# A change to a kernel

A Trainium2 kernel in raw Bass. Each change is traced through the code before it is run; then its result is given, and at the end why.

## The inputs

From the reference program:

~~~python
D_MODEL = 1024
BATCH = 1
SEQ = 256
DEPTH = 2
EPS = 1e-6
ROPE_THETA = 10000.0
D_FF = 2816
CONV_K = 4
BLOCK = 128
D_MIX = 2 * D_MODEL
SSD_WIDTH = D_MIX // 2
SSD_HEAD_DIM = 64
SSD_HEADS = SSD_WIDTH // SSD_HEAD_DIM
SSD_GROUPS = 2
SSD_STATE = 128
SSD_CONV_DIM = SSD_WIDTH + 2 * SSD_GROUPS * SSD_STATE
SSD_CHUNK = 128
ML_WIDTH = D_MIX - SSD_WIDTH
ML_HEADS = 4
ML_V_DIM = ML_WIDTH // ML_HEADS
ML_QK_DIM = ML_V_DIM // 2
ML_CHUNK = 128
HY_SPLITS = (SSD_WIDTH, SSD_CONV_DIM, SSD_HEADS, ML_HEADS * ML_QK_DIM, ML_HEADS * ML_QK_DIM,
             ML_WIDTH, ML_WIDTH, ML_HEADS, ML_HEADS)
HY_IN = sum(HY_SPLITS)
ATT_HEAD_DIM = 64
ATT_HEADS = D_MODEL // ATT_HEAD_DIM
IDX_HEADS = ATT_HEADS // 2
IDX_DIM = ATT_HEAD_DIM
TOPK_MAX = 256
SA_SPLITS = (ATT_HEADS * ATT_HEAD_DIM, ATT_HEAD_DIM, ATT_HEAD_DIM, IDX_HEADS * IDX_DIM, IDX_DIM, IDX_HEADS)
SA_IN = sum(SA_SPLITS)
N_EVEN = (DEPTH + 1) // 2
N_ODD = DEPTH // 2
GRID_W = 64
NA_HEADS = 8
NA_HEAD_DIM = 64
def setup_inputs(seed=0):
    out = dict(first_inputs(seed))
    for name, value in second_inputs(seed + 1).items():
        if name != "x":
            out[name + "_2"] = value
    return out
def setup_inputs(seed=0):
    import zlib
    import numpy as np
    out = dict(_drawn_inputs(seed))
    spreads = {}
    factors = {'hy_conv_b': 2.89,
     'hy_d_skip': 3.611,
     'hy_igate_bias': 64.0,
     'hy_mlstm_norm': 3.438,
     'sa_q_norm': 8.0,
     'sa_k_norm': 8.0,
     'na_q_norm_2': 8.0,
     'na_k_norm_2': 8.0,
     'na_rpb_2': 5.971,
     'gla_gf_up_2': 2.669,
     'gla_gf_bias_2': 22.546,
     'gla_gb_bias_2': 43.04,
     'gla_out_norm_2': 3.886,
     'mla_cq_norm_2': 8.0,
     'mla_ckv_norm_2': 8.0,
     'mla_q_norm_2': 8.0,
     'mla_k_norm_2': 8.0,
     'ffn2_norm_2': 2.696,
     'gla_gb_up_2': 8.0}
    for name, (base, spread) in spreads.items():
        noise = np.random.default_rng([zlib.crc32(name.encode()), seed]).standard_normal(out[name].shape)
        drawn = base * np.exp(spread * noise) if base else spread * noise
        out[name] = __import__('jax').numpy.asarray(drawn.astype(out[name].dtype))
    for name, factor in factors.items():
        out[name] = (out[name] * factor).astype(out[name].dtype)
    return out
~~~

## The kernel

This version passes the check below. Parts that the changes do not touch are left out, as marked.

~~~python
from contextlib import ExitStack
import concourse.bass as bass
import numpy as np
from concourse import mybir
F32 = mybir.dt.float32
F32R = mybir.dt.float32r
BF16 = mybir.dt.bfloat16
I32 = mybir.dt.int32
ALU = mybir.AluOpType
ACT = mybir.ActivationFunctionType
AX = mybir.AxisListType
P = 128
S = 256
TT = S // P
D = 1024
KD = D // P
# ... lines 17 to 21 left out
SLOTS = 4
LEAD = 3
SLOT = 2048
COLS = 256
# ... lines 26 to 60 left out
MLA_H, MLA_NOPE, MLA_R, MLA_DV = 4, 128, 64, 128
# ... lines 62 to 72 left out
N_GA, N_GB = 96, 94
# ... lines 74 to 89 left out
def constants():
# ... lines 91 to 104 left out
    half = MLA_R // 2
# ... lines 106 to 115 left out
    def __call__(self, sem, n=1):
# ... lines 117 to 132 left out
        self.see, self.banks, self.piece = Tally(), Banks(), 0
# ... lines 134 to 139 left out
def two_blocks(nc, A, out):
    with ExitStack() as ctx:
        def sb(name, shape, dt=F32, where=ctx):
            return where.enter_context(nc.sbuf_tensor(name, shape, dt))
        def sem(name):
            return ctx.enter_context(nc.semaphore(name))
        xT = sb("xT", [P, KD, S])
        hT = sb("hT", [P, 2, KD, S], F32R)
# ... lines 148 to 161 left out
        gain = sb("gain", [P, N_GA + N_GB])
# ... lines 163 to 165 left out
        zeros = sb("zeros", [P, P], BF16)
# ... lines 167 to 170 left out
        squares = sb("squares", [P, 2048])
# ... lines 172 to 181 left out
        x_tok = squares[:, :].rearrange("p (a d) -> p a d", a=TT)
        gdec = sb("gdec", [P, 2, 2, 4])
        heads4 = sb("heads4", [ML_H, 1])
        acc = ctx.enter_context(nc.psum_tensor("acc", [P, 4, 512], F32))
        bank = ctx.enter_context(nc.psum_tensor("bank", [P, 4, 512], F32))
# ... lines 187 to 193 left out
        ctx.enter_context(nc.sbuf_tensor("later_room", [P, TT * SSD_W + ML_H * S], F32))
# ... lines 195 to 231 left out
        with ExitStack() as m:
# ... lines 233 to 280 left out
            g_raw = acc[:, 2:4, :].rearrange("p d (a n) -> p d a n", a=TT)
            ke = mix[:, 0, :].rearrange("p (d a n) -> p d a n", d=2, a=TT)
            gst = soft[:, :, :, :].rearrange("p n a s -> p (n a s)").rearrange("p (d j n v) -> p d j n v", d=2, j=2, n=3)
            am = squares[:, 0:512].rearrange("p (d a n) -> p d a n", d=2, a=TT)
            glT = mix[0:16, 1, 0:512].rearrange("p (d s) -> p d s", d=2)
            gl_rows = mix[0:17, 1, 0:512].rearrange("p (d s) -> p d s", d=2)
            gqT, gkT = (squares[:, n:n + 512].rearrange("p (j s) -> p j s", j=2) for n in (1024, 1536))
            a_in = squares[:, 1024:2048].rearrange("p (h a n) -> p h a n", h=GLA_H, a=TT)
        raw_in = [sem(f"raw_in{i}") for i in range(SLOTS)]
        hi_ready, lo_ready = sem("hi_ready"), sem("lo_ready")
        flip_hi = sem("flip_hi")
        full = [sem(f"bank_full{i}") for i in range(4)]
# ... lines 293 to 298 stand in the diff
        sa_flip, sa_flipped, sa_value = sem("sa_flip_full"), sem("sa_flipped"), sem("sa_value_full")
        sa_out_hi, sa_out_lo = sem("sa_out_hi"), sem("sa_out_lo")
        sa_mask, sa_diag_made, sa_summed = sem("sa_mask_ready"), sem("sa_diag_made"), sem("sa_index_summed")
# ... lines 302 to 325 left out
        acc_full, acc_taken = sem("acc_full"), sem("acc_taken")
        x_ready, hT_hi, hT_ready = sem("x_ready"), sem("hT_hi"), sem("hT_ready")
        x_squares, sums_ready, sums_full = sem("x_squares"), sem("sums_ready"), sem("sums_full")
# ... lines 329 to 346 left out
        steps = {n: sem(f"{n}_step") for n in ("pe", "act", "dve", "pool", "sp")}
# ... lines 348 to 359 left out
        def acc_pair(b):
            return acc[:, b, :].rearrange("p (k s) -> p k s", k=2)
# ... lines 362 to 376 left out
        def load(t, src):
# ... lines 378 to 382 left out
            t.e.dma_start(dst, src).then_inc(raw_in[n % SLOTS], 16)
# ... lines 384 to 391 left out
        def split_hi(t, n):
            if n < len(PIECES):
                size = PIECES[n]
                t.e.wait_ge(raw_in[n % SLOTS], 16 * (n // SLOTS + 1))
                t.e.activation(part_hi[:, n % SLOTS, 0:size], raw[:, n % SLOTS, 0:size], ACT.Copy).then_inc(hi_ready, 1)
        def split_lo(t, n):
            if n < len(PIECES):
                size = PIECES[n]
                t.e.wait_ge(hi_ready, n + 1)
                t.e.tensor_tensor(part_lo[:, n % SLOTS, 0:size], raw[:, n % SLOTS, 0:size],
                                  part_hi[:, n % SLOTS, 0:size].bitcast(F32), ALU.subtract).then_inc(lo_ready, 1)
# ... lines 403 to 405 left out
        def next_lo(t):
            t.piece += 1
            split_lo(t, t.piece - 1 + LEAD)
        def through(t):
            return SLOTS + t.piece
        def arrived(t):
            n = t.piece
            t.piece += 1
            t.e.wait_ge(lo_ready, n + 1)
            return n % SLOTS
        def slot_cols(s, part, w=COLS):
            return parts[part][:, s, 0:KD * w].rearrange("p (k c) -> p k c", k=KD)
        def slot_rows(s, part, n=D):
            return parts[part][:, s, 0:2 * n].rearrange("p (k c) -> p k c", k=2)
        PASSES = ((0, 0), (0, 1), (1, 0))
# ... lines 421 to 428 stand in the diff
        def split_hi_opening(t, g):
            t.e.wait_ge(raw_in[0] if g else first_raw, 16)
            t.e.activation(opening_half(part_hi, g), opening_half(raw, g), ACT.Copy).then_inc(hi_ready if g else first_hi, 1)
        def split_lo_opening(t, g):
            t.e.wait_ge(hi_ready if g else first_hi, 1)
            t.e.tensor_tensor(opening_half(part_lo, g), opening_half(raw, g), opening_half(part_hi, g).bitcast(F32),
                              ALU.subtract).then_inc(lo_ready if g else first_lo, 1)
        def ffn_sync(t, wg, wu, wd):
# ... lines 437 to 440 left out
            if t.piece == 1:
                t.e.wait_ge(x_in[1], 16)
# ... lines 443 to 450 left out
        def up_banks(c, which):
            return (acc if c % 2 else bank)[:, 2 * which:2 * which + 2, :]
        def high_of(banks):
            return banks[:, :, 0:S]
        def low_of(banks):
# ... lines 456 to 465 stand in the diff
                        mm = pe.matmul(tiles[:, f, :].rearrange("p (h s) -> p h s", h=2),
                                       slot_cols(s, 0)[:, k, f * P:(f + 1) * P], hT[:, :, k, :], start=(first and k == 0),
                                       stop=(not first and k == KD - 1), skip_group_check=True)
                return mm
            def narrow(first):
                for f in range(2):
                    for k in range(KD):
                        mm = pe.matmul(tiles[:, f, 0:S], slot_cols(s, 1)[:, k, f * P:(f + 1) * P], hT[:, 0, k, :],
                                       start=(first and k == 0), stop=(not first and k == KD - 1), skip_group_check=True)
                return mm
            if narrow_first:
                narrow(True)
                mm = wide(False)
            else:
                wide(True)
                if between:
                    between()
                mm = narrow(False)
            mm.then_inc(piece_done, 1)
        def ffn_up_first(t, s, hi_k, both_k):
            pe = t.e
            def narrow(f, ks):
                for k in ks:
                    if f == 0:
                        hi_k(k)
                    pe.matmul(up_banks(0, 0)[:, f, 0:S], slot_cols(s, 1)[:, k, f * P:(f + 1) * P], hT[:, 0, k, :],
                              start=(k == 0), stop=False, skip_group_check=True)
            def both(f, ks):
                for k in ks:
                    if f == 0:
                        both_k(k)
                    mm = pe.matmul(up_banks(0, 0)[:, f, :].rearrange("p (h s) -> p h s", h=2),
                                   slot_cols(s, 0)[:, k, f * P:(f + 1) * P], hT[:, :, k, :], start=False,
                                   stop=(k == KD - 1), skip_group_check=True)
# ... lines 500 to 507 left out
                    mm = both(f, (k,))
            mm.then_inc(piece_done, 1)
        def ffn_up_opening(t, hi_k, both_k):
# ... lines 511 to 532 stand in the diff
                mm = pe.matmul(acc[:, d // 2, (d % 2) * S:(d % 2 + 1) * S], rows_hl(w)[:, d * P:(d + 1) * P], moving(g),
                               start=(first and d % 2 == 0 and g + w == 0), stop=(last and g == 1),
                               skip_group_check=True)
            return mm
        def ffn_down(t, b, s, k0, k1, split_end):
            pe = t.e
            tiles = down_banks(b)
            narrow_first = (3 * b + k0 // 8) % 2 == 0
            def wide(f, first):
                for k in range(k0, k1):
                    mm = pe.matmul(tiles[:, f, :].rearrange("p (h s) -> p h s", h=2),
                                   slot_cols(s, 0)[:, k - k0, f * P:(f + 1) * P], ff[:, :, k, :], start=(first and k == 0),
                                   stop=(not first and k == FF_K - 1), skip_group_check=True)
                return mm
            def narrow(f, first):
                for k in range(k0, k1):
                    mm = pe.matmul(tiles[:, f, 0:S], slot_cols(s, 1)[:, k - k0, f * P:(f + 1) * P], ff[:, 0, k, :],
                                   start=(first and k == 0), stop=(not first and k == FF_K - 1), skip_group_check=True)
# ... lines 551 to 556 left out
            elif narrow_first:
# ... lines 558 to 567 left out
        def ffn_tensor(t, k):
            pe = t.e
            all_taken(t)
            if k == 0:
# ... lines 572 to 581 stand in the diff
                    if c == 1 and which == 1:
                        pe.wait_ge(up_out, done + 1)
                        if k == 0:
                            flip_gains_tensor(t)
                        root_row_tensor(t, bank[:, 3, :])
                    if c > 1:
                        pe.wait_ge(up_out if which else gate_out, done + c - 1)
                    if c == 2 and which == 1:
                        pe.wait_ge(root_row_ready, t.roots)
                    ffn_up(t, c, s, which)
            last_of_acc, last_of_bank = done + CHUNKS - 1, done + CHUNKS
            room = ((gate_out, last_of_acc), (gate_out, last_of_bank), (up_out, last_of_bank), (up_out, last_of_acc))
            for b in range(4):
                for j, (k0, k1) in enumerate(DOWN_KS):
                    s = arrived(t)
# ... lines 597 to 604 left out
        def out_flip_tensor(t, b):
            pe = t.e
            for k in range(2):
                if b == 3 and k == 0:
                    pe.wait_ge(first_ready, 8)
                else:
                    pe.wait_ge(x_ready, 4 * STAGES + b + 1)
# ... lines 612 to 616 left out
        def ffn_scalar(t, k):
            act = t.e
            p = t.piece
            for c in range(CHUNKS):
                n = CHUNKS * k + c
                v = silu_gate[:, c % 2, :]
                act.wait_ge(piece_done, SLOTS + p + 2 * c + 1)
# ... lines 624 to 627 left out
                act.activation(low_rows[:, 0, :, :], low_of(up_banks(c, 0)), ACT.Copy).then_inc(gate_low, 1)
# ... lines 629 to 632 left out
                act.wait_ge(piece_done, SLOTS + p + 2 * c + 2)
                if c:
                    act.wait_ge(up_out, n)
                act.activation(low_rows[:, 1, :, :], low_of(up_banks(c, 1)), ACT.Copy).then_inc(up_low, 1)
# ... lines 637 to 651 left out
        def ffn_down_scalar(t, at):
            act = t.e
            def high(k):
                act.activation(hT[:, 0, k, :], xT[:, k, :], ACT.Copy, scale=gain[:, at + k:at + k + 1]).then_inc(hT_hi, 1)
            def low_out(f0, f1):
                act.activation(down_rows[:, f0:f1, :], low_of(down_banks(b))[:, f0:f1, :], ACT.Copy).then_inc(down_low, 1)
            for b in range(4):
# ... lines 659 to 662 left out
                if b < 3:
                    act.wait_ge(piece_done, SLOTS + t.piece + 1)
                    low_out(0, 2)
                    next_hi(t)
                    act.wait_ge(x_ready, t.see(x_ready))
# ... lines 668 to 670 left out
                else:
                    act.wait_ge(first_ready, t.see(first_ready))
                    if at is not None:
                        high(2 * b)
                    act.wait_ge(x_ready, t.see(x_ready))
                    if at is not None:
                        high(2 * b + 1)
                if at is not None:
                    act.activation(square_rows[:, b, :, :], xT[:, 2 * b:2 * b + 2, :], ACT.Square).then_inc(x_squares, 1)
            next_hi(t)
            if at is None:
                x_out_scalar(t, 3)
        def x_out_scalar(t, b):
            for n, w in ((0, P), (1, P)) if b == 3 else ((0, S),):
                c = b * S + n * P
                t.e.wait_ge(out_full, b + 1 + n)
                t.e.activation(x_tok[:, :, c:c + w], down_banks(b)[:, n, 0:TT * w].rearrange("p (a c) -> p a c", a=TT),
                               ACT.Copy).then_inc(x_token, 1)
        def ffn_vector(t, k):
            dve = t.e
            p = t.piece
            for c in range(CHUNKS):
                n = CHUNKS * k + c
                v = silu_gate[:, c % 2, :].rearrange("p (f s) -> p f s", f=2)
# ... lines 695 to 701 stand in the diff
                    dve.wait_ge(gate_out, n + 1)
                    dve.tensor_tensor(v, v, root_rows(2), ALU.mult).then_inc(gate_scaled, 1)
                    next_lo(t)
# ... lines 705 to 710 stand in the diff
                    dve.wait_ge(gate_out, n + 1)
                    dve.tensor_tensor(v, v, root_rows(2), ALU.mult).then_inc(gate_scaled, 1)
                dve.wait_ge(up_out, n + 1)
# ... lines 714 to 720 left out
                dve.tensor_tensor(ff[:, 1, 2 * c:2 * c + 2, :], v, ff[:, 0, 2 * c:2 * c + 2, :].bitcast(F32), ALU.subtract)\
# ... lines 722 to 724 left out
        def ffn_down_vector(t, at):
            dve = t.e
            def added(k0, k1, sig):
                v, f0, f1 = xT[:, k0:k1, :], k0 % 2, k0 % 2 + k1 - k0
# ... lines 729 to 740 left out
            def low(k):
                dve.wait_ge(hT_hi, t.see(hT_hi))
                dve.scalar_tensor_tensor(hT[:, 1, k, :], xT[:, k, :], gain[:, at + k:at + k + 1],
                                         hT[:, 0, k, :].bitcast(F32), ALU.mult, ALU.subtract).then_inc(hT_ready, 1)
            for b in range(4):
                next_lo(t)
                next_lo(t)
                if b < 3:
                    dve.wait_ge(piece_done, SLOTS + t.piece + 1)
# ... lines 750 to 754 left out
                else:
# ... lines 756 to 759 left out
                    dve.wait_ge(piece_done, SLOTS + t.piece + 1)
# ... lines 761 to 763 left out
                if at is not None:
                    dve.wait_ge(x_squares, t.see(x_squares))
# ... lines 766 to 768 left out
            if at is not None:
                dve.tensor_tensor(sums[:, :], squares[:, 0:S], squares[:, S:2 * S], ALU.add).then_inc(sums_ready, 1)
            next_lo(t)
        def acc_is_free(t):
            t.e.wait_ge(acc_taken, 4 * t.acc_uses)
            t.e.wait_ge(root_row_ready, t.roots)
            t.acc_uses += 1
        def hT_waits(t):
            n, m = t.see(hT_ready, KD) - KD, t.see(hT_hi, KD) - KD
            return lambda k: t.e.wait_ge(hT_hi, m + k + 1), lambda k: t.e.wait_ge(hT_ready, n + k + 1)
        def root_col_tensor(t, out):
            pe = t.e
            pe.wait_ge(sums_ready, t.see(sums_ready))
            for a in range(TT):
                mm = pe.matmul(out[:, a:a + 1], sums[:, a * P:(a + 1) * P], one_col[:, :], start=True, stop=True)
            mm.then_inc(sums_full, 1)
# ... lines 785 to 792 left out
        def pre_scalar(t, at):
            act = t.e
            for b in range(4):
                act.wait_ge(x_ready, t.see(x_ready))
                for k in (2 * b, 2 * b + 1):
                    act.activation(hT[:, 0, k, :], xT[:, k, :], ACT.Copy, scale=gain[:, at + k:at + k + 1])\
                        .then_inc(hT_hi, 1)
            act.activation(squares[:, :], xT[:, :, :].rearrange("p k s -> p (k s)"), ACT.Square).then_inc(x_squares, 1)
            if t.piece:
                next_hi(t)
        def root_row_scalar(t):
            act = t.e
            act.wait_ge(root_row_full, t.see(root_row_full))
            act.activation(root_row[:, :], acc[:, 1, 0:S], ACT.Copy).then_inc(root_row_ready, 1)
            act.wait_ge(root_row_ready, t.see(root_row_ready))
        def acc_filled(t, b, all_told=False):
            if b < 3 or all_told:
                t.e.wait_ge(acc_full, t.see(acc_full))
            else:
                t.e.wait_ge(piece_done, SLOTS + t.piece + 2)
        def add_vector(t, b, scale):
            dve = t.e
            acc_filled(t, b, scale is None)
            v = xT[:, 2 * b:2 * b + 2, :]
            if scale is None:
                ins = dve.tensor_copy(v, acc_pair(b))
            else:
                ins = dve.scalar_tensor_tensor(v, acc_pair(b), scale, v, ALU.mult, ALU.add)
            ins.then_inc(x_ready, 1)
            dve.wait_ge(x_ready, t.see(x_ready))
            dve.sem_inc(acc_taken, 1)
            t.see(acc_taken)
        def pre_vector(t, at, scale):
# ... lines 826 to 828 left out
            def low(b):
                dve.wait_ge(hT_hi, t.see(hT_hi, 2))
                for k in (2 * b, 2 * b + 1):
                    dve.scalar_tensor_tensor(hT[:, 1, k, :], xT[:, k, :], gain[:, at + k:at + k + 1],
                                             hT[:, 0, k, :].bitcast(F32), ALU.mult, ALU.subtract).then_inc(hT_ready, 1)
# ... lines 834 to 841 left out
        def sums_vector(t):
            dve = t.e
            dve.wait_ge(x_squares, t.see(x_squares))
            for n in (1024, 512):
                t.link(dve.tensor_tensor(squares[:, 0:n], squares[:, 0:n], squares[:, n:2 * n], ALU.add))
            dve.tensor_tensor(sums[:, :], squares[:, 0:S], squares[:, S:2 * S], ALU.add).then_inc(sums_ready, 1)
        def root_col_vector(t, out):
            dve = t.e
            dve.wait_ge(sums_full, t.see(sums_full))
            t.link(dve.tensor_copy(stat[:, 0, 0:TT], out[:, 0:TT]))
            y, w = root_vector(t, stat[:, 0, 0:TT], D, last_factor=True)
            dve.tensor_tensor(root_col[:, :], y, w, ALU.mult).then_inc(root_col_ready, 1)
        def rms_scalar(t, src, n, d):
# ... lines 855 to 861 left out
            act.activation(sq, src, ACT.Square).then_inc(squares_ready, 1)
# ... lines 863 to 885 left out
        def squares_wanted(t):
            t.e.sem_inc(norm_src, 1)
# ... lines 888 to 919 left out
        def flip_out(t, dst, n, scale, rows_out, mine):
            for k0 in range(0, n, 2):
# ... lines 922 to 925 left out
                ks = range(k0, min(k0 + 2, n))
# ... lines 927 to 938 left out
        def flip_scalar(t, dst, n, scale=None, rows_out=P):
# ... lines 940 to 946 left out
        def flip_alone_vector(t, n):
            t.e.sem_inc(flip_src, 1)
            for k0 in range(0, n, 2):
                t.banks.take()
        def flip_vector(t, dst, n, scale=None, rows_out=P):
            t.e.sem_inc(flip_src, 1)
# ... lines 953 to 955 left out
        def split_flip_scalar(t, dst, n, scale=None):
# ... lines 957 to 964 left out
        def split_flip_vector(t, dst, n, scale=None, signal=True):
            if signal:
                t.e.sem_inc(flip_src, 1)
# ... lines 968 to 1035 left out
        def pair_scalar(t, pair, dst, done, func=ACT.Copy, scale=root_col):
            for a in range(TT):
                if a == 0:
                    t.e.wait_ge(full[pair[0]], t.banks.filled[pair[0]])
                else:
                    t.e.wait_ge(piece_done, SLOTS + done)
# ... lines 1042 to 1059 left out
        def project_rows_vector(t, dsts, scale=1.0):
# ... lines 1061 to 1067 left out
        def down_tensor(t, actT, n, hT_k=None):
            pe = t.e
            acc_is_free(t)
            for k0 in range(0, n, 2):
                s = arrived(t)
                for d in range(KD):
# ... lines 1074 to 1078 left out
                    if k0 == n - 2 and d in (1, 3, 5):
                        mm.then_inc(acc_full, 1)
# ... lines 1081 to 1109 left out
        def out_piece(t, actT, k0, first=False, last=False):
            pe = t.e
            s = arrived(t)
            for d in range(KD):
# ... lines 1114 to 1116 left out
                if last and d in (1, 3, 5):
                    mm.then_inc(acc_full, 1)
            mm.then_inc(piece_done, 1)
        def hybrid_tensor(t):
# ... lines 1121 to 1125 left out
            hi_k, low_k = hT_waits(t)
# ... lines 1127 to 1183 left out
            def spread(n, h):
# ... lines 1185 to 1188 left out
                pe.matmul(bank_of(b).rearrange("p (k n) -> p k n", k=4), hy_ident[:, :], masks, start=False, stop=True,
                          skip_group_check=True).then_inc(full[b], 1)
# ... lines 1191 to 1318 left out
        def hybrid_scalar(t):
# ... lines 1320 to 1345 left out
            def v_out(dst):
                b = t.banks.take(by_piece=True)
                act.wait_ge(piece_done, SLOTS + t.piece + 1)
# ... lines 1349 to 1459 left out
        def hybrid_vector(t):
# ... lines 1461 to 1475 left out
            def xbc_out(i, b, piece):
                dve.wait_ge(piece_done, SLOTS + piece)
# ... lines 1478 to 1480 left out
                dve.sem_inc(hy_rows_in, 1)
# ... lines 1482 to 1544 left out
            dve.sem_inc(hy_decay_in, 1)
# ... lines 1546 to 1660 left out
            dve.sem_inc(hy_roots, 1)
# ... lines 1662 to 1725 left out
        def out_row_first(t):
            pe = t.e
            s = t.piece % SLOTS
            pe.wait_ge(hi_ready, t.piece + 1)
# ... lines 1730 to 1743 left out
        def out_rows_tail(t):
# ... lines 1745 to 1747 left out
            for d, k in order:
# ... lines 1749 to 1751 left out
                if k == 7 and d in (1, 3, 5):
                    mm.then_inc(acc_full, 1)
            mm.then_inc(piece_done, 1)
        def sparse_tensor(t):
# ... lines 1756 to 1775 left out
            pe.wait_ge(acc_taken, 4 * t.acc_uses)
# ... lines 1777 to 1876 left out
        def flip_scaled_scalar(t, dst, n, scale=1.0):
# ... lines 1878 to 1884 left out
        def sparse_scalar(t):
# ... lines 1886 to 1890 left out
            def out_of(j, b=None):
# ... lines 1892 to 1894 left out
                act.wait_ge(piece_done, SLOTS + n0 + j + 1)
# ... lines 1896 to 1913 left out
            act.activation(squares[:, 1024:1024 + TT * 64].rearrange("p (a d) -> p a d", a=TT), sa[:, :, SA_K:SA_K + 64],
                           ACT.Square).then_inc(squares_ready, 1)
# ... lines 1916 to 1934 left out
            def root_of(half):
                v, w = stat[:, 1, 16 * half:16 * half + 16], stat[:, 3, 16 * half:16 * half + 16]
                act.wait_ge(sa_mean, half + 1)
                t.link(act.activation(w, v, ACT.Ln))
                t.link(act.activation(v, w, ACT.Exp, scale=-0.5))
                act.activation(stat[:, 2, 16 * half:16 * half + 16], v, ACT.Copy, scale=-1.0).then_inc(sa_root, 1)
# ... lines 1941 to 1967 left out
            for j in range(1, SA_H // 2 + 2):
# ... lines 1969 to 1978 left out
                if j > 1:
                    act.wait_ge(sa_value, j - 1)
                    act.activation(hT[:, 0, j - 2, :], bank[:, value_bank, 0:S], ACT.Copy).then_inc(sa_out_hi, 1)
# ... lines 1982 to 1993 left out
        def sparse_vector(t):
# ... lines 1995 to 2032 left out
            dve.sem_inc(flip_src, 2)
# ... lines 2034 to 2047 left out
            dve.sem_inc(flip_src, 1)
# ... lines 2049 to 2061 left out
            dve.sem_inc(flip_src, 2)
# ... lines 2063 to 2066 left out
            dve.sem_inc(norm_src, 1)
# ... lines 2068 to 2118 left out
            for j in range(SA_H // 2 + 2):
# ... lines 2120 to 2125 left out
                if j > 1:
                    dve.wait_ge(sa_out_hi, j - 1)
                    dve.tensor_tensor(hT[:, 1, j - 2, :], bank[:, value_bank, 0:S], hT[:, 0, j - 2, :].bitcast(F32),
                                      ALU.subtract).then_inc(sa_out_lo, 1)
# ... lines 2130 to 2185 left out
        def branch_tensor(t, k0, second_half=None):
# ... lines 2187 to 2190 left out
            for a in range(TT):
# ... lines 2192 to 2199 left out
                if k0 and a == 0:
                    mm.then_inc(acc_full, 1)
            mm.then_inc(piece_done, 1)
        def branch_halves_tensor(t, k0):
# ... lines 2204 to 2207 left out
            for n in range(2):
# ... lines 2209 to 2214 left out
                if k0 and n == 0:
                    mm.then_inc(acc_full, 1)
            mm.then_inc(piece_done, 1)
        def combine(t, n, parts=(0, 1)):
            dve = t.e
            for a in parts:
                if a == 0:
                    dve.wait_ge(acc_full, t.see(acc_full))
# ... lines 2223 to 2230 left out
            dve.sem_inc(acc_taken, 4)
            t.see(acc_taken, 4)
            dve.sem_inc(gt_free, 1)
        def combine_half(t, n):
            dve = t.e
            if n == 0:
                dve.wait_ge(acc_full, t.see(acc_full))
# ... lines 2238 to 2243 left out
            dve.sem_inc(acc_taken, 2)
# ... lines 2245 to 2251 left out
        def na_tensor(t, l, pair):
# ... lines 2253 to 2284 left out
            for i in range(NA_H + 3):
# ... lines 2286 to 2296 left out
                if i >= 4 and i % 2 == 0:
# ... lines 2298 to 2301 left out
                    for st in range(TT):
                        for h in (h0, h0 + 1):
                            r = lo(h)
                            mm = pe.matmul(acc[r:r + 64, 3, 0:S], z[:, st, Z_NV + h * 64:Z_NV + (h + 1) * 64],
                                           soft_pT[:, h % 2, st * S:(st + 1) * S], start=(st == 0), stop=(st == TT - 1),
                                           skip_group_check=True)
# ... lines 2308 to 2324 left out
        def na_scalar(t, l, pair):
# ... lines 2326 to 2358 left out
            for i in range(NA_H + 3):
# ... lines 2360 to 2363 left out
                if i >= 4 and i % 2 == 0:
                    n = i // 2 - 2
                    act.wait_ge(na_value, pairs + n + 1)
                    act.activation(brT[:, 0, n, :], acc[:, 3, 0:S], ACT.Copy).then_inc(na_hi, 1)
                h = i - 2
                if 0 <= h < NA_H:
                    act.wait_ge(na_flip, base + h + 1)
                    act.activation(soft_pT[:, h % 2, :], acc[:, 2, :], ACT.Copy).then_inc(na_flipped, 1)
# ... lines 2372 to 2421 left out
        def grow(t):
# ... lines 2423 to 2434 left out
            dve.sem_inc(gla_qk, 1)
# ... lines 2436 to 2512 left out
        def gla_vector(t, l):
# ... lines 2514 to 2516 left out
            for d in range(2):
# ... lines 2518 to 2534 left out
                dve.sem_inc(taken[of_half[1 - c % 2]], 1)
# ... lines 2536 to 2542 left out
            dve.sem_inc(gla_state, 1)
# ... lines 2544 to 2704 left out
        def triple_tensor(t, l):
# ... lines 2706 to 2708 left out
            hi_k, low_k = hT_waits(t)
# ... lines 2710 to 2732 left out
            pe.wait_ge(acc_taken, 4 * t.acc_uses)
# ... lines 2734 to 2801 left out
            pe.wait_ge(acc_taken, 4 * t.acc_uses - 2)
# ... lines 2803 to 2811 left out
            pe.wait_ge(acc_taken, 4 * t.acc_uses)
# ... lines 2813 to 2818 left out
            for k0 in range(2, KD, 2):
                s = arrived(t)
                for d in range(KD):
# ... lines 2822 to 2825 left out
                    if k0 == KD - 2 and d in (1, 3, 5):
                        mm.then_inc(acc_full, 1)
                mm.then_inc(piece_done, 1)
        def triple_scalar(t, l):
# ... lines 2830 to 2834 left out
            for j, b in enumerate(first):
# ... lines 2836 to 2838 left out
                else:
                    act.wait_ge(piece_done, SLOTS + t.piece + 1)
# ... lines 2841 to 2923 left out
            for k0 in range(0, KD, 2):
# ... lines 2925 to 2927 left out
                act.activation(hT[:, 0, k0:k0 + 2, :], halves(b), ACT.Copy, scale=0.5).then_inc(mix_hi, 1)
# ... lines 2929 to 2932 left out
        def triple_vector(t, l):
# ... lines 2934 to 2945 left out
            dve.sem_inc(c_roots, 1)
# ... lines 2947 to 2973 left out
            dve.sem_inc(norm_src, 1)
# ... lines 2975 to 3017 left out
            dve.sem_inc(na_src, 1)
# ... lines 3019 to 3039 left out
            for k0 in range(0, KD, 2):
# ... lines 3041 to 3045 left out
                dve.scalar_tensor_tensor(hT[:, 1, k0:k0 + 2, :], halves(b), 0.5, hT[:, 0, k0:k0 + 2, :].bitcast(F32),
                                         ALU.mult, ALU.subtract).then_inc(taken[b], 1)
# ... lines 3048 to 3069 left out
        def setup_vector(t):
# ... lines 3071 to 3073 left out
            dve.tensor_tensor(w_gates_s[:, 1, :, :], w_gates[:, :, :], w_gates_s[:, 0, :, :].bitcast(F32), ALU.subtract)
# ... lines 3075 to 3084 left out
            t.link(dve.tensor_scalar(n, n, magic, None, ALU.subtract))
# ... lines 3086 to 3093 left out
            t.link(dve.tensor_scalar(rope_t[:, 0:2, :], rope_t[:, 0:2, :], pi_in, -pi_in, ALU.min, ALU.max))
            dve.sem_inc(to_act, 1)
        block = ctx.enter_context(nc.Block())
# ... lines 3097 to 3105 stand in the diff
                ffn_sync(t, *FFNS[2 * n + 1][:3])
            for n, (c, w) in enumerate(((0, S), (S, S), (2 * S, S), (3 * S, P), (3 * S + P, P))):
                sp.wait_ge(x_token, n + 1)
                sp.dma_start(out[0].rearrange("(a p) d -> p a d", p=P)[:, :, c:c + w],
                             x_tok[:, :, c:c + w]).then_inc(out_done, 16)
            sp.wait_ge(out_done, 80)
# ... lines 3112 to 3132 left out
        for v in (A["na_q_norm_2"], A["na_k_norm_2"]):
            for half in range(2):
                small(gain_rows[at:at + DEPTH, 1, half * 64:(half + 1) * 64], v)
# ... lines 3136 to 3151 left out
        def _(act):
            t = Thread(act, steps["act"])
            act.dma_start(ident, A["constants"][:, 0:P]).then_inc(ident_in, 16)
            act.dma_start(*first_gain).then_inc(first_gain_in, 16)
            b = filled(t)
# ... lines 3157 to 3169 stand in the diff
                ffn_down_scalar(t, MIXERS[n][0])
                MIXERS[n][3](t, *MIXERS[n][5])
                pre_scalar(t, FFNS[2 * n + 1][3])
# ... lines 3173 to 3175 left out
        def _(pool):
# ... lines 3177 to 3184 left out
            pool.wait_ge(piece_done, SLOTS + len(FFN_PIECES) + len(MIXER_PIECES[0]) - 7)
# ... lines 3186 to 3202 left out
            for at in (0, 4):
                half = slice(at, at + 4)
# ... lines 3205 to 3211 left out
                t.done(pool.tensor_tensor(halves_of[1][:, :, half, :], turned[2][:, :, half, :], turned[3][:, :, half, :],
                                          ALU.add), sa_late_turned)
            win = late(C_WIN, GRID_W)
            for l in range(DEPTH):
# ... lines 3216 to 3219 left out
                for a in range(TT):
                    for half in range(2):
                        for r in range(ROWS):
                            row = r - (2 * a + half) + WIN_R - 1
# ... lines 3224 to 3226 left out
                            dst = na_bias[half * 64:(half + 1) * 64, :, a, r * GRID_W:(r + 1) * GRID_W]
                            pool.wait_ge(piece_done, pieces_through(l + 1) + 5 + (2 * a + half) * ROWS + r)
# ... lines 3229 to 3232 left out
                    v = na_bias[:, h, :, :].rearrange("p a (r c) -> p (a r) c", c=GRID_W)
                    t.link(pool.tensor_tensor(v, v, win.unsqueeze(1).to_broadcast([P, TT * ROWS, GRID_W]), ALU.add))
                pool.sem_inc(bias_ready, 1)
# ... lines 3236 to 3268 stand in the diff
                ffn_vector(t, 2 * n)
                if n == 0:
                    dve.wait_ge(to_dve, t.see(to_dve))
                ffn_down_vector(t, MIXERS[n][0])
                MIXERS[n][4](t, *MIXERS[n][5])
                if n in (1, 2):
                    dve.sem_inc(bias_room, 1)
                pre_vector(t, FFNS[2 * n + 1][3], 1.0)
                ffn_vector(t, 2 * n + 1)
                ffn_down_vector(t, None if n == 3 else FFNS[2 * n + 2][3])
        @block.tensor
        def _(pe):
# ... lines 3281 to 3286 stand in the diff
                if c % 2 == 0:
                    pe.wait_ge(x_in[c // 2], 16)
                if c == 1:
# ... lines 3290 to 3292 left out
                        .then_inc(full[b], 1)
                for k in (2 * c, 2 * c + 1):
                    for a in range(TT):
# ... lines 3296 to 3301 stand in the diff
                MIXERS[n][2](t, *MIXERS[n][5])
                ffn_tensor(t, 2 * n + 1)
            out_flip_tensor(t, 3)
# ... lines 3305 to 3311 left out
def kernel(**inputs):
# ... lines 3313 to 3322 left out
    out = nc.dram_tensor("out_x", (1, S, D), F32, kind="ExternalOutput").ap()
# ... lines 3324 to 3326 left out
~~~

## The check

Each version is built for the chip and then run in the instruction-level simulator with its race detector on. The run must end, and the outputs must be finite and agree with the reference within bounds. A version can fail by a data race, a semaphore race, a deadlock, NaN or inf, wrong values, a read of memory that it has not written, or a refusal by the build. The simulator fills memory that was never written with NaN and refuses most reads of bytes that still belong to an earlier tile.

## Change 1, to the kernel above

~~~diff
--- before.py
+++ after.py
@@ -293,6 +293,7 @@
         taken = [sem(f"bank_taken{i}") for i in range(4)]
         piece_done = sem("piece_done")
         first_raw, first_hi, first_lo = sem("first_raw"), sem("first_hi"), sem("first_lo")
+        zeros_made, x_late = sem("zeros_made"), sem("x_late_copied")
         ident_in, first_gain_in, small_in, later_in, gains_in = sem("ident_in"), sem("first_gain_in"), sem("small_in"), sem("later_in"), sem("gains_in")
         x_in = [sem(f"x_in{i}") for i in range(2)]
         sa_score, sa_max, sa_exp, sa_norm = sem("sa_score_full"), sem("sa_max_ready"), sem("sa_exp_ready"), sem("sa_norm_ready")
@@ -421,8 +422,11 @@
         def opening_half(v, g):
             return v[:, 0, g * KD * COLS // 2:(g + 1) * KD * COLS // 2]
         def load_opening(t, w):
-            t.e.wait_ge(piece_done, 1)
             for g, landed in ((0, first_raw), (1, raw_in[0])):
+                c = slice(g * D // 2, (g + 1) * D // 2)
+                t.e.dma_start(x_tok[:, :, c], A["x"][0].rearrange("(a p) d -> p a d", p=P)[:, :, c]).then_inc(x_in[g], 16)
+                if g == 0:
+                    t.e.wait_ge(piece_done, 1)
                 t.e.dma_start(opening_half(raw, g).rearrange("p (k c) -> p k c", k=KD // 2),
                               cols_of(w, 0)[:, g * KD // 2:(g + 1) * KD // 2, :]).then_inc(landed, 16)
             t.piece += 1
@@ -456,10 +460,11 @@
             return banks[:, :, S:2 * S]
         def down_banks(b):
             return (acc, bank, bank, acc)[b][:, (0, 0, 2, 2)[b]:(2, 2, 4, 4)[b], :]
-        def ffn_up(t, c, s, which, between=None):
+        def ffn_up(t, c, s, which, between=None, narrow_first=None):
             pe = t.e
             tiles = up_banks(c, which)
-            narrow_first = which == 0
+            if narrow_first is None:
+                narrow_first = which == 0
             def wide(first):
                 for f in range(2):
                     for k in range(KD):
@@ -511,22 +516,22 @@
             pe = t.e
             for g in range(2):
                 ks = range(g * KD // 2, (g + 1) * KD // 2)
+                pe.wait_ge(hi_ready if g else first_hi, 1)
+                for k in ks:
+                    hi_k(k)
+                    both_k(k)
+                    for f in range(2):
+                        pe.matmul(up_banks(0, 0)[:, f, :].rearrange("p (h s) -> p h s", h=2),
+                                  slot_cols(0, 0)[:, k, f * P:(f + 1) * P], hT[:, :, k, :], start=(k == 0),
+                                  stop=False, skip_group_check=True)
                 if g == 0:
                     pe.wait_ge(first_lo, 1)
                 else:
                     arrived(t)
                 for f in range(2):
                     for k in ks:
-                        if f == 0:
-                            hi_k(k)
-                        pe.matmul(up_banks(0, 0)[:, f, 0:S], slot_cols(0, 1)[:, k, f * P:(f + 1) * P], hT[:, 0, k, :],
-                                  start=(k == 0), stop=False, skip_group_check=True)
-                for k in ks:
-                    both_k(k)
-                    for f in range(2):
-                        mm = pe.matmul(up_banks(0, 0)[:, f, :].rearrange("p (h s) -> p h s", h=2),
-                                       slot_cols(0, 0)[:, k, f * P:(f + 1) * P], hT[:, :, k, :], start=False,
-                                       stop=(k == KD - 1), skip_group_check=True)
+                        mm = pe.matmul(up_banks(0, 0)[:, f, 0:S], slot_cols(0, 1)[:, k, f * P:(f + 1) * P], hT[:, 0, k, :],
+                                       start=False, stop=(k == KD - 1), skip_group_check=True)
             mm.then_inc(piece_done, 1)
         def down_tile(pe, rows_hl, moving, d, first, last, passes=PASSES):
             for g, w in passes:
@@ -572,10 +577,20 @@
                 ffn_up_opening(t, *hT_waits(t))
             else:
                 ffn_up_first(t, arrived(t), *hT_waits(t))
-            ffn_up(t, 0, arrived(t), 1, between=lambda: root_col_tensor(t, acc[:, 3, :]))
+            if k == 0:
+                pe.wait_ge(hi_ready, 2)
+                ffn_up(t, 0, t.piece % SLOTS, 1, between=lambda: arrived(t))
+                root_col_tensor(t, acc[:, 3, :])
+            else:
+                ffn_up(t, 0, arrived(t), 1, between=lambda: root_col_tensor(t, acc[:, 3, :]))
             done = CHUNKS * k
             for c in range(1, CHUNKS):
                 for which in range(2):
+                    if k == 0 and c == 1 and which == 0:
+                        pe.wait_ge(acc_taken, 4 * t.acc_uses)
+                        pe.wait_ge(hi_ready, 3)
+                        ffn_up(t, c, t.piece % SLOTS, which, between=lambda: arrived(t), narrow_first=False)
+                        continue
                     s = arrived(t)
                     if c == 1 and which == 0:
                         pe.wait_ge(acc_taken, 4 * t.acc_uses)
@@ -695,7 +710,9 @@
                 dve.wait_ge(piece_done, SLOTS + p + 2 * c + 1)
                 dve.wait_ge(gate_low, n + 1)
                 dve.tensor_tensor(v, high_of(up_banks(c, 0)), low_rows[:, 0, :, :], ALU.add).then_inc(gate_out, 1)
-                if c == 0:
+                if n == 0:
+                    pass
+                elif c == 0:
                     next_lo(t)
                     root_col_vector(t, acc[:, 3, :])
                 else:
@@ -705,6 +722,9 @@
                 dve.wait_ge(piece_done, SLOTS + p + 2 * c + 2)
                 dve.wait_ge(up_low, n + 1)
                 dve.tensor_tensor(up_rows, high_of(up_banks(c, 1)), low_rows[:, 1, :, :], ALU.add).then_inc(up_out, 1)
+                if n == 0:
+                    root_col_vector(t, acc[:, 3, :])
+                    next_lo(t)
                 if c == 0:
                     next_lo(t)
                     dve.wait_ge(root_row_ready, t.see(root_row_ready))
@@ -3097,9 +3117,6 @@
         @block.sync
         def _(sp):
             t = Thread(sp, steps["sp"])
-            for half in range(2):
-                c = slice(half * 512, (half + 1) * 512)
-                sp.dma_start(x_tok[:, :, c], A["x"][0].rearrange("(a p) d -> p a d", p=P)[:, :, c]).then_inc(x_in[half], 16)
             for n in range(4):
                 ffn_sync(t, *FFNS[2 * n][:3])
                 MIXERS[n][1](t, *MIXERS[n][5])
@@ -3157,13 +3174,18 @@
             act.activation(gain[:, 0:N_GF], bank[:, b, 0:N_GF], ACT.Copy).then_inc(taken[b], 1)
             act.wait_ge(taken[b], t.banks.uses[b])
             for b in range(4):
-                act.wait_ge(x_ready, t.see(x_ready))
+                act.wait_ge(acc_full, b + 1)
                 for k in (2 * b, 2 * b + 1):
-                    act.activation(hT[:, 0, k, :], xT[:, k, :], ACT.Copy, scale=gain[:, k:k + 1]).then_inc(hT_hi, 1)
-                if b in (1, 2):
-                    split_hi_opening(t, b - 1)
+                    act.activation(hT[:, 0, k, :], acc_pair(b)[:, k % 2, :], ACT.Copy, scale=gain[:, k:k + 1])\
+                        .then_inc(hT_hi, 1)
+                if b % 2:
+                    split_hi_opening(t, b // 2)
+            act.activation(squares[:, 0:1024], acc[:, 0:2, :].rearrange("p b n -> p (b n)"), ACT.Square)
             split_hi(t, 1)
-            act.activation(squares[:, :], xT[:, :, :].rearrange("p k s -> p (k s)"), ACT.Square).then_inc(x_squares, 1)
+            act.activation(squares[:, 1024:2048], acc[:, 2:4, :].rearrange("p b n -> p (b n)"), ACT.Square).then_inc(x_squares, 1)
+            act.activation(xT[:, 4:8, :].rearrange("p k s -> p (k s)"), acc[:, 2:4, :].rearrange("p b n -> p (b n)"), ACT.Copy)\
+                .then_inc(x_late, 1)
+            t.see(x_ready, 4)
             split_hi(t, 2)
             for n in range(4):
                 ffn_scalar(t, 2 * n)
@@ -3236,33 +3258,32 @@
         @block.vector
         def _(dve):
             t = Thread(dve, steps["dve"])
-            dve.memset(zeros[:, :], 0.0)
+            dve.memset(zeros[:, :], 0.0).then_inc(zeros_made, 1)
             dve.memset(one_col[:, :], 1.0)
             dve.memset(w_gates[:, :, :], 0.0)
             dve.memset(gate_bias[:, :], 0.0)
             t.done(dve.memset(ones[:, :], 1.0), setup_v)
             dve.memset(hrow[:, :, :], 0.0)
             dve.memset(mv[:, :, :, ML_V:ML_VA], 1.0)
-            add_vector(t, 0, None)
-            add_vector(t, 1, None)
             t.banks.take()
             all_taken(t)
             def low_part(k):
                 if k % 2 == 0:
                     dve.wait_ge(hT_hi, t.see(hT_hi, 2))
-                dve.scalar_tensor_tensor(hT[:, 1, k, :], xT[:, k, :], gain[:, k:k + 1], hT[:, 0, k, :].bitcast(F32),
-                                         ALU.mult, ALU.subtract).then_inc(hT_ready, 1)
-            low_part(0)
-            low_part(1)
-            add_vector(t, 2, None)
-            add_vector(t, 3, None)
-            split_lo_opening(t, 0)
-            low_part(2)
-            low_part(3)
-            split_lo_opening(t, 1)
-            for k in range(4, KD):
-                low_part(k)
+                dve.scalar_tensor_tensor(hT[:, 1, k, :], acc_pair(k // 2)[:, k % 2, :], gain[:, k:k + 1],
+                                         hT[:, 0, k, :].bitcast(F32), ALU.mult, ALU.subtract).then_inc(hT_ready, 1)
+            for g in range(2):
+                for k in range(g * KD // 2, (g + 1) * KD // 2):
+                    low_part(k)
+                split_lo_opening(t, g)
+            add_vector(t, 0, None)
+            add_vector(t, 1, None)
             split_lo(t, 1)
+            dve.wait_ge(x_late, 1)
+            dve.sem_inc(x_ready, 2)
+            dve.sem_inc(acc_taken, 2)
+            for counted in (acc_full, acc_taken, x_ready):
+                t.see(counted, 2)
             sums_vector(t)
             split_lo(t, 2)
             for n in range(4):
@@ -3281,6 +3302,11 @@
             t = Thread(pe, steps["pe"])
             t.acc_uses = t.roots = 0
             pe.sem_inc(piece_done, SLOTS)
+            def turn_over(n):
+                for _ in range(n):
+                    pe.matmul(bank[:, 3, 0:P], zeros[:, :], zeros[:, :], start=True, stop=True)
+            pe.wait_ge(zeros_made, 1)
+            turn_over(40)
             pe.wait_ge(setup_v, 1)
             pe.wait_ge(ident_in, 16)
             for c in range(4):
@@ -3296,6 +3322,8 @@
                         mm = pe.transpose(acc[:, c, (k % 2) * S + a * P:(k % 2) * S + (a + 1) * P],
                                           x_tok[:, a, k * P:(k + 1) * P], ident)
                 mm.then_inc(acc_full, 1)
+                if c % 2:
+                    turn_over(16 if c == 1 else 8)
             t.acc_uses = 1
             for n in range(4):
                 ffn_tensor(t, 2 * n)
~~~

### Trace

1. The diff in order.
- New semaphores `zeros_made` and `x_late`.
- `load_opening`: takes over the two `x_tok` DMAs (`x_in[0]`, `x_in[1]`), interleaved with the two opening weight halves.
- `ffn_up`: gains an optional `narrow_first`.
- `ffn_up_opening`: wide high-part pass first, narrow low-part pass after it, in `bank[:, 0:2]`.
- `ffn_tensor`: for k=0, pieces 1 and 2 start on `hi_ready` and call `arrived` between passes; the root column in `acc[:, 3]` follows piece 1.
- `ffn_vector`: for n=0, `root_col_vector` and one `next_lo` move after `up_out`.
- SP: loses the x loads.
- ACT opening: reads `acc` instead of `xT`, squares in two halves, copies `xT[:, 4:8]`.
- DVE opening: low parts read `acc`, two `add_vector` calls remain, `sem_inc` makes up the other counts.
- PE: `turn_over` dummy matmuls into `bank[:, 3, 0:P]`.

2. x loads. SP issues x columns 0:512, waits `piece_done` >= 1, then issues weight half 0, x columns 512:1024 and weight half 1. PE runs `pe.sem_inc(piece_done, SLOTS)` before its `zeros_made` wait, so the SP wait is met. Transposes c=0,1 read columns 0:511 after `x_in[0]`; c=2,3 read 512:1023 after `x_in[1]`. The call inside `ffn_sync` is in left-out lines; its printed `t.piece == 1` wait on `x_in[1]` sees a DMA already issued. The loads hold.

3. Dummy matmuls. Who writes `zeros`? DVE's memset with `.then_inc(zeros_made, 1)`, which PE waits for. Operands are bf16 [P,P] and the output is 128 fp32 columns, inside one bank. Does bank 3 hold something live? The gains flip goes into bank `b`, whose choice is in left-out lines; nothing printed points to 3. The first `ffn_up` use of bank 3 starts with `start=True` on the same engine, and matmuls land in issue order. The dummies leave nothing behind.

4. ACT opening. It waits `acc_full` >= b+1, so bank b's transposes are complete, then writes `hT[:, 0, 2b]` and `hT[:, 0, 2b+1]` from `acc_pair(b)[:, k % 2, :]`. That is the layout the transposes wrote. PE is meanwhile in later banks. After b=1 it makes `first_hi`, after b=3 `hi_ready`=1. `squares` aliases `x_tok`: can the Square overwrite unread tokens? The ACT wait for `acc_full` >= 4 puts every transpose before it. That closes it.

5. DVE opening. `low_part(k)` waits `hT_hi` 2, 4, 6, 8 at k=0, 2, 4, 6. Its inputs are one PSUM tensor, a gain scalar and one SBUF tensor, so only one tensor input is from PSUM. `gain` was written by ACT before `hT_hi`. `all_taken` now comes before the low parts, and the gains copy by ACT depends on no DVE add, so no cycle arises. Then `split_lo_opening(0)` needs `first_hi` and `split_lo_opening(1)` needs `hi_ready` 1, both produced independently of DVE adds.

6. Counts. `add_vector` 0 and 1 bring `x_ready` and `acc_taken` to 2. After `x_late`, `sem_inc` adds 2 to each, giving 4. The DVE tally: `see(..., 2)` on all three counters gives 4. The ACT tally: `t.see(x_ready, 4)` replaces four single ones. Later absolute waits of `4 * STAGES + b + 1` are undisturbed.

7. Freeing of `acc`. Does `acc_taken`=4 cover every reader? ACT's unsignalled Square of banks 0:2, the Square of 2:4 and the copy precede `x_late` on a strict FIFO queue. DVE's low parts precede `add_vector`, which waits on its own `x_ready`. So the PE write into `acc[:, 0:2]` for piece 2, behind `pe.wait_ge(acc_taken, 4 * t.acc_uses)` = 4, is safe. `acc[:, 3]` for the root column waits `sums_ready`, and `sums_vector` comes after DVE's `x_late` wait. `xT[:, 4:8]` is read and updated by DVE only after that same wait.

8. Concurrent PSUM reads. ACT's Square of `acc[:, 0:2]` has no wait against DVE's `low_part` or `add_vector` 0 and 1. The Trainium skill's PSUM page says that even ACT and DVE reads of one bank and quadrant collide if simultaneous. They do not conflict over data, as neither writes.
By time: ACT reaches the first Square after `split_hi_opening(1)` (1024 elements, near 1 us), while DVE spends two 256-element ops on bank 3. The Square, (172+1024)/1.2, is about 1.0 us; DVE spends about 1.2 us in `split_lo_opening(1)`, (1024+151)/0.96, before `add_vector(0)`. Next ACT is in `split_hi(1)`, 2048 SBUF elements, while DVE reads banks 0 and 1. ACT then takes banks 2:4 with DVE in SBUF work. They are apart in this schedule but unordered by semaphore, so a real risk stays open.

9. Opening matmuls. For f=0,1 the wide pass at k=0 has `start=True` over all 512 columns, then k=1..3 accumulate. Narrow k=0..3 adds into columns 0:S with `start=False`. Group 1 repeats for k=4..7; the last narrow op has stop set at k=7. The three products hi·hi, hi·lo and lo·hi all appear once. `first_hi` and `first_lo` guard half 0; `hi_ready` 1 and `arrived` (`lo_ready` 1) guard half 1.

10. Pieces 1 and 2. Piece 1: `t.piece % SLOTS` = 1, `hi_ready` 2, wide into `bank[:, 2:4]`; `arrived` waits `lo_ready` 2; narrow follows. Piece 2: slot 2, `hi_ready` 3, wide first into `acc[:, 0:2]`, `arrived` waits `lo_ready` 3. ACT makes `split_hi` 1 and 2, DVE `split_lo` 1 and 2, before either waits on these pieces. `piece_done` is raised after the narrow pass, so slot reuse waits for all reads. The `continue` skips no condition that applies to c=1, which=0.

11. Root column moved after `up_out`. PE's c=1, which=1 waits `up_out` >= 1 and then writes `acc[:, 2:4]`; `up_out` no longer covers DVE's read of `acc[:, 3, 0:2]`. Is there another edge? That piece is n=3, and `s = arrived(t)` waits `lo_ready` >= 4. The counts are 1 (opening), 2, 3, and 4 from `split_lo(3)`, which is the `next_lo` placed after `root_col_vector`. So DVE's read is complete first. Two `next_lo` calls still occur in c=0, so the tally is unchanged.

12. Could that move deadlock? DVE waits `up_low`, then `sums_full`. PE makes `sums_full` right after piece 1, needing only `sums_ready`. The root row on PE needs `up_out` and the root column, both produced by then. ACT's lines around `next_hi` are left out; nothing printed makes `up_low` wait on the root column.

13. Weighing. Counts, slot edges and accumulation flags close. The riskiest new access is the PE write to `acc[:, 3]` after `root_col_vector`, closed by `s = arrived(t)` with `lo_ready` >= 4. The remaining doubt is the unordered ACT and DVE reads of one PSUM bank, which are read against read and apart in time. The forecast is a pass, with a bank conflict as the likeliest alternative.

Verdict before the run: it passes the check (chance of passing: 77 in 100).

### Result

The version failed with a data race.

~~~text
PsumBankConflict: PSUM bank conflict (core 0): Activation READ(acc) and the earlier DVE READ(acc) both use PSUM bank 0, partitions 0-31, and nothing orders them: the earlier instruction is DVE instruction #9 and engine Activation is only synchronized with DVE instructions through #5.
Prior Instruction I-3867 : DVE TensorScalarPtr out=[dt.float32r@hT_set+2304:[[4096, 128], [1, 256]]] in=[dt.float32@acc_set+256:[[2048, 128], [1, 256]], dt.float32@gain_set+1:[[190, 128], [1, 1]], dt.float32@hT_set+256:[[4096, 128], [1, 256]]] op0=AluOpType.mult reverse0=False op1=AluOpType.subtract reverse1=False apply_transpose=False is_tensor_scalar_addr=False is_scalar_tensor_tensor=True is_tensor_tensor_scan=False negate_second_output=False  update:S[hT_ready]++1
Current Instruction I-872 : ACT Activation out=[dt.float32@squares_set:[[2048, 128], [1, 1024]]] in=[dt.float32@acc_set:[[2048, 128], [1, 1024]], 0, 1, 0] func=ActivationFunctionType.Square 
~~~

## Trying a fix

Step 8 names the fault: nothing orders ACT's Square of acc[:, 0:2] against DVE's low_part, here k=1 on bank 0, nor against add_vector 0 and 1. The later banks 2:4 have the same slip. The repair orders each of these pairs, since the check accepts no timing argument.

~~~diff
--- before.py
+++ after.py
@@ -3181,6 +3181,8 @@
                 if b % 2:
                     split_hi_opening(t, b // 2)
-            act.activation(squares[:, 0:1024], acc[:, 0:2, :].rearrange("p b n -> p (b n)"), ACT.Square)
+            act.wait_ge(hT_ready, 4)
+            act.activation(squares[:, 0:1024], acc[:, 0:2, :].rearrange("p b n -> p (b n)"), ACT.Square).then_inc(x_late, 1)
             split_hi(t, 1)
+            act.wait_ge(hT_ready, 8)
             act.activation(squares[:, 1024:2048], acc[:, 2:4, :].rearrange("p b n -> p (b n)"), ACT.Square).then_inc(x_squares, 1)
             act.activation(xT[:, 4:8, :].rearrange("p k s -> p (k s)"), acc[:, 2:4, :].rearrange("p b n -> p (b n)"), ACT.Copy)\
@@ -3277,8 +3279,9 @@
                     low_part(k)
                 split_lo_opening(t, g)
+            dve.wait_ge(x_late, 1)
             add_vector(t, 0, None)
             add_vector(t, 1, None)
             split_lo(t, 1)
-            dve.wait_ge(x_late, 1)
+            dve.wait_ge(x_late, 2)
             dve.sem_inc(x_ready, 2)
             dve.sem_inc(acc_taken, 2)
~~~

hT_ready 4 ends DVE's low reads of banks 0 and 1 before the first Square, and hT_ready 8 ends those of banks 2 and 3 before the second. x_late 1 holds add_vector back until the first Square is done; x_late 2 covers the copy. The low parts wait only on hT_hi, so no cycle forms. The remaining risk is a hidden conflict or wait in left-out lines around the moved root column. Chance of passing: 80 in 100.

The patched version passed the check.

The run confirms that the waits order the conflicting reads of `acc`; no run tested the waits separately, and the patched version was not run on a chip. It cures the fault, giving up the overlap of the Squares with DVE's reads of the same banks. "The low parts wait only on hT_hi" is false: `all_taken(t)` precedes them, and `split_lo_opening(t, 0)`, between the groups, waits for `first_hi`. ACT signals `first_hi`, and `taken[b]` for the gains, before its new waits. The body of `all_taken` is left out, so that no cycle runs through it rests on the run that passed.

## Why change 1 failed

The deciding rule, from the check's message and the Trainium skill's PSUM page, is that two engines must be ordered on one bank and quadrant, reads included. Before the change, the low parts and the Square read `xT` in SBUF, and only DVE's `add_vector` read these banks here. The page measures `PSUM_COLLISION` and wrong data when such reads overlap, so a chip is exposed too.

The trace in hindsight. Step 8 found the missing order, then set estimated durations against it: "They are apart in this schedule but unordered by semaphore". Step 13 reduced this to a remaining doubt. The assumption was that distance in time satisfies a race check. Step 8's "They do not conflict over data, as neither writes" is also false as reassurance, since colliding reads can return wrong data on a chip. The check runs with the race detector on, so the missing semaphore path already decided the case.

The estimate was also incomplete: it left out the `acc_full`, `first_raw` and `raw_in` waits, which can shift the engines by DMA arrival. Step 7 is true about reuse of the banks by PE, but it orders no ACT read against a DVE read of `low_part`, `add_vector` 0 or `add_vector` 1. The patched version closes the `add_vector` pair, which step 8 also named, with `dve.wait_ge(x_late, 1)`.

To carry over. When a change moves accesses from SBUF to the PSUM banks themselves, list every pair of accesses by two different engines to one bank and quadrant, reads against reads included, and require an ordering through semaphores for each. Estimated timing does not close a pair.
